# A change to a kernel

A Trainium2 kernel in raw Bass. Each change is traced through the code before it is run; then its result is given, and at the end why.

## The inputs

From the reference program:

~~~python
D_MODEL = 1024
BATCH = 1
SEQ = 512
DEPTH = 2
CONV_CH = D_MODEL // 2
CONV_K = 3
SGU_WIDTH = D_MODEL // 2
SGU_GROUPS = 4
SGU_GROUP_CH = SGU_WIDTH // SGU_GROUPS
CHUNK = 128
ATT_HEADS = 8
HEAD_DIM = 64
ATT_WIDTH = ATT_HEADS * HEAD_DIM
Q_BLOCK = 128
N_BRANCH = 3
D_FF = ((8 * D_MODEL + 3 * 256 - 1) // (3 * 256)) * 256
IN_COLS = 3 * CONV_CH + 2 * SGU_WIDTH + 3 * ATT_WIDTH + N_BRANCH * D_MODEL
EPS = 1e-6
kernel_name = "hybrid_gated_conv_sgu_stickbreaking"
_drawn_inputs = setup_inputs
def setup_inputs(seed: int = 0) -> dict:
    key = jax.random.key(seed)
    ks = jax.random.split(key, 17)
    L, D = DEPTH, D_MODEL
    nrm = lambda k, shape, s: jax.random.normal(k, shape, jnp.float32) * s
    return {
        "x": jax.random.normal(ks[0], (BATCH, SEQ, D), jnp.float32),
        "mix_norm_g": 1.0 + nrm(ks[1], (L, D), 0.02),
        "w_in": nrm(ks[2], (L, D, IN_COLS), D ** -0.5),
        "b_gate": nrm(ks[3], (L, N_BRANCH * D), 0.02),
        "conv_w": nrm(ks[4], (L, CONV_K, CONV_CH), CONV_K ** -0.5),
        "conv_b": nrm(ks[5], (L, CONV_CH), 0.02),
        "sgu_ln_g": 1.0 + nrm(ks[6], (L, SGU_WIDTH), 0.02),
        "sgu_ln_b": nrm(ks[7], (L, SGU_WIDTH), 0.02),
        "sgu_w": nrm(ks[8], (L, SGU_GROUPS, CHUNK, CHUNK), CHUNK ** -0.5),
        "sgu_b": nrm(ks[9], (L, SGU_GROUPS, CHUNK), 0.02),
        "q_norm_g": 1.0 + nrm(ks[10], (L, HEAD_DIM), 0.02),
        "k_norm_g": 1.0 + nrm(ks[11], (L, HEAD_DIM), 0.02),
        "w_branch_out": nrm(ks[12], (L, N_BRANCH, CONV_CH, D), CONV_CH ** -0.5),
        "w_o": nrm(ks[13], (L, D, D), D ** -0.5),
        "ffn_norm_g": 1.0 + nrm(ks[14], (L, D), 0.02),
        "w_gate_up": nrm(ks[15], (L, D, 2 * D_FF), D ** -0.5),
        "w_down": nrm(ks[16], (L, D_FF, D), D_FF ** -0.5),
    }
def setup_inputs(seed=0):
    import zlib
    import numpy as np
    out = dict(_drawn_inputs(seed))
    spreads = {}
    factors = {'b_gate': 7.976,
     'conv_b': 3.722,
     'sgu_ln_g': 8.0,
     'sgu_ln_b': 8.0,
     'sgu_b': 6.004,
     'q_norm_g': 8.0,
     'k_norm_g': 8.0,
     'ffn_norm_g': 2.938}
    for name, (base, spread) in spreads.items():
        noise = np.random.default_rng([zlib.crc32(name.encode()), seed]).standard_normal(out[name].shape)
        drawn = base * np.exp(spread * noise) if base else spread * noise
        out[name] = __import__('jax').numpy.asarray(drawn.astype(out[name].dtype))
    for name, factor in factors.items():
        out[name] = (out[name] * factor).astype(out[name].dtype)
    return out
~~~

## The kernel

This version passes the check below. Parts that the changes do not touch are left out, as marked.

~~~python
from contextlib import ExitStack
import concourse.bass as bass
from concourse import mybir
P = 128
T = 512
NT = T // P
D = 1024
KD = D // P
L = 2
CH = D // 2
KC = CH // P
HD = 64
PAIRS = CH // (2 * HD)
DFF = 2816
KF = DFF // P
PARTS = [(0, 8), (8, 8), (16, 6)]
EPS = 1e-6
MASKED = -1e30
C_B, C_C, C_X, C_U, C_SV, C_Q, C_K, C_V, C_G = [CH * i for i in range(8)] + [8 * CH]
RAW = 4
AHEAD = 3
NB = 4
UP, UA, UM, UO = 10, 8 * 3 + 6, 4 * KD, KD
UF = [2 * n + KD for _, n in PARTS]
B_P, B_A, B_M, B_O = 0, UP, UP + UA, UP + UA + UM
B_F = [B_O + UO, B_O + UO + UF[0], B_O + UO + UF[0] + UF[1]]
UL = B_F[2] + UF[2]
assert UL % RAW == 0
R_GM, R_GF, R_BG, R_CW, R_CB, R_GQ, R_GK, NPAR = 0, 8, 16, 40, 52, 56, 57, 58
Z_BLOCKS = [(0, [0]), (1, [1, 3]), (2, [2])]
Z_AT = {0: 0, 1: 0, 3: 384, 2: 0}
S_AT = {0: 0, 1: 512, 3: 896, 2: 1024}
S_COLS = [(0, 512), (512, 512), (1024, 256)]
M_P, M_PAIR, M_PAIR_LAST = 5, 6, 3
M_LAYER = M_P + (PAIRS - 1) * M_PAIR + M_PAIR_LAST + 1
CHAINS = 2 + 2 * PAIRS
F32 = mybir.dt.float32
F32R = mybir.dt.float32r
ALU = mybir.AluOpType
ACT = mybir.ActivationFunctionType
class Units:
    def __init__(self, quad, off=0):
        self.quad, self.off = quad, off
    def count(self, c, credit=0):
        return self.quad * 4 + (self.off + c + 1 + credit)
    def round(self, c, step=1):
        return self.quad * step + ((self.off + c) // 4 + 1) * step
    def slot(self, c):
        return (self.off + c) % 4
def places(l):
    q = UL // 4
    return {
        "P": Units(l * q),
        "A": lambda j: Units(l * q + (B_A // 4) + j * 2, B_A % 4),
        "M": lambda m: Units(l * q + B_M // 4 + m),
        "O": lambda i: Units(l * q + B_O // 4 + i),
        "GU": lambda p, i: Units(l * q + B_F[p] // 4 + i),
        "WD": lambda p, i: Units(l * q + (B_F[p] + 2 * PARTS[p][1]) // 4 + i),
    }
def build(nc, x, mix_norm_g, w_in, b_gate, conv_w, conv_b, sgu_ln_g, sgu_ln_b, sgu_w, sgu_b,
          q_norm_g, k_norm_g, w_branch_out, w_o, ffn_norm_g, w_gate_up, w_down, out):
    ctx = ExitStack()
    with ctx:
        plan = [(nc.sbuf_base + 31) // 32 * 32]
        def sb(name, shape, dt=F32, at=None):
            size = 4
            for n in shape[1:]:
                size *= n
            if at is None:
                at = plan[0]
                plan[0] += (size + 31) // 32 * 32
            t = nc.alloc_sbuf_tensor_at(name, shape, dt, offset=at)
            offsets[name] = at
            return t
        offsets = {}
        def sem(name):
            return ctx.enter_context(nc.semaphore(name))
# ... lines 78 to 85 left out
        ident_r = sb("ident_r", [P, P], F32R)
        neg_tri = sb("neg_tri", [P, P], F32R)
        neg_ones = sb("neg_ones", [P, P], F32R)
        mask_add = sb("mask_add", [P, P], F32R)
# ... lines 90 to 106 left out
        yc_hi = sb("yc_hi", [P, KC, T], F32R)
        yc_lo = sb("yc_lo", [P, KC, T], F32R)
# ... lines 109 to 120 left out
        QT = sb("QT", [P, T])
        KT = sb("KT", [P, T])
        conv_in = sb("conv_in", [P, 2 + T])
        N0 = sb("N0", [P, T])
        N1 = sb("N1", [P, T])
# ... lines 126 to 128 left out
        q_twice = sb("q_twice", [P, 2, T], F32R)
        k_both = sb("k_both", [P, 2, T], F32R)
        q_lo = sb("q_lo", [P, T], F32R)
        v_hi = sb("v_hi", [P, NT, P], F32R)
        v_lo = sb("v_lo", [P, NT, P], F32R)
        mix_hi = sb("mix_hi", [P, NT, P], F32R)
        mix_lo = sb("mix_lo", [P, NT, P], F32R)
        t_s = sb("t_s", [P, 1280])
        s_hi = sb("s_hi", [P, 1280], F32R)
        s_lo = sb("s_lo", [P, 1280], F32R)
# ... lines 139 to 142 left out
        bank = [ctx.enter_context(nc.psum_tensor(f"bank{i}", [P, T], F32)) for i in range(NB)]
        z = [ctx.enter_context(nc.psum_tensor(f"z{i}", [P, T], F32)) for i in range(3)]
        misc = ctx.enter_context(nc.psum_tensor("misc", [P, T], F32))
# ... lines 146 to 171 left out
        misc_done = sem("misc_done")
        misc_free = sem("misc_free")
# ... lines 174 to 186 left out
        qk_nrm = sem("qk_nrm")
# ... lines 188 to 190 left out
        v_hi_ok = sem("v_hi_ok")
        v_ok = sem("v_ok")
        slab_in = sem("slab_in")
        z_done = sem("z_done")
# ... lines 195 to 199 left out
        a_exp = sem("a_exp")
        a_hi = sem("a_hi")
        a_lo = sem("a_lo")
        yc_hi_ok = sem("yc_hi_ok")
        yc_ok = sem("yc_ok")
        ya_pre = sem("ya_pre")
        ya_hi_ok = sem("ya_hi_ok")
# ... lines 207 to 229 left out
            def cols(w, l, c0, r0=0, kc=KD):
                return w[l].rearrange("(c p) n -> p c n", p=P)[:, r0:r0 + kc, bass.ds(c0, P)]
            def load(at, c, src, kc=KD):
                sp.wait_ge(unit_done, at.count(c))
                sp.dma_start(raw[at.slot(c)][:, 0:kc, :], src).then_inc(raw_full[at.slot(c)], 16)
# ... lines 235 to 263 left out
                def attention_loads(j, last):
                    at = pl["A"](j)
                    order = [C_V + P * j]
                    if not last:
                        order += [C_Q + P * (j + 1), C_K + P * (j + 1)]
                    order += [C_B + P * j, C_C + P * j, C_X + P * j, C_U + P * j, C_G + P * j]
                    for c, c0 in enumerate(order):
                        load(at, c, cols(w_in, l, c0))
# ... lines 272 to 304 left out
            def triangle(t, keep, fill, base, mult, step):
                nc.gpsimd.affine_select(out=t, in_=t, compare_op=keep, fill=fill, base=base,
                                        pattern=[[step, P]], channel_multiplier=mult)
# ... lines 308 to 316 left out
            def square_sum(nth, c):
                pool.wait_ge(x_new, nth + 1)
                dst = sq_sum if c == 0 else sq_one
                nc.gpsimd.tensor_tensor(dst, xT[:, c, :], xT[:, c, :], ALU.mult)
                pool.drain()
                if c:
                    add = nc.gpsimd.tensor_tensor(sq_sum, sq_sum, sq_one, ALU.add)
                    if c == KD - 1:
                        add.then_inc(sq_ok, 1)
                    pool.drain()
            def head_square(nth, src, n_misc=None):
                pool.wait_ge(qk_raw, nth)
                if n_misc is not None:
                    pool.wait_ge(misc_done, n_misc)
                    pool.sem_inc(passed, 1)
                nc.gpsimd.tensor_tensor(S2[:, :], src[:, :], src[:, :], ALU.mult)
                nc.gpsimd.tensor_tensor(sq_hi[:, :], src[:, :], src[:, :], ALU.mult)
                pool.drain()
                nc.gpsimd.tensor_tensor(sq_lo[:, :], S2[:, :], sq_hi[:, :].bitcast(F32), ALU.subtract
                                        ).then_inc(qk_sq, 1)
# ... lines 337 to 358 left out
        def _(pe):
            mm = nc.tensor.matmul
            def unit(at, c, his, los, dsts=None, kc=KD, k0=0, ready=None):
                wh, wl = w_hi[at.slot(c)], w_lo[at.slot(c)]
                dsts = dsts or [bank[at.slot(c)]]
                per = kc // len(dsts)
                def w_hi_passes(k):
                    if ready:
                        pe.wait_ge(ready[0], ready[1] + (k + 1))
                    dst = dsts[k // per]
                    mm(dst[:, :], wh[:, k0 + k, :], his[k], start=(k % per == 0), stop=False)
                    mm(dst[:, :], wh[:, k0 + k, :], los[k], start=False, stop=False)
                def w_lo_pass(k):
                    return mm(dsts[k // per][:, :], wl[:, k0 + k, :], his[k], start=False, stop=(k % per == per - 1))
                pe.wait_ge(bank_free[at.slot(c)], at.round(c))
                pe.wait_ge(hi_done, at.count(c))
                late = 1 if ready else 0
                for k in range(kc - late):
                    w_hi_passes(k)
                pe.wait_ge(lo_done, at.count(c))
                for k in range(kc - late):
                    last = w_lo_pass(k)
                if late:
                    w_hi_passes(kc - 1)
                    last = w_lo_pass(kc - 1)
                last.then_inc(unit_done, 1)
            xh = [xg_hi[:, k, :] for k in range(KD)]
            xl = [xg_lo[:, k, :] for k in range(KD)]
            def turn(dst, src):
                for n in range(4):
                    last = nc.tensor.transpose(dst[:, n * P:(n + 1) * P], src(n), ident[:, :])
                return last
            def four_transposes(n_misc, src, what, value):
                pe.wait_ge(what, value)
                pe.wait_ge(misc_free, n_misc + 1)
                turn(misc, src).then_inc(misc_done, 1)
            def scores(h3, j_pairs, e):
                pe.wait_ge(a_exp, h3 + 3)
                pe.wait_ge(qk_ok, j_pairs * 2 + 2)
                rows = slice(HD * e, HD * e + HD)
                for g, blocks in Z_BLOCKS:
                    for n, i in enumerate(blocks):
                        dst = z[g][:, Z_AT[i]:Z_AT[i] + T - P * i]
                        ks, qs = slice(P * i, P * i + P), slice(P * i, T)
                        mm(dst, k_both[:, e, ks], q_twice[:, e, qs], start=(n == 0), stop=False, skip_group_check=True)
                        mm(dst, k_both[rows, e, ks], q_lo[rows, qs], start=False, stop=False, skip_group_check=True)
                        last = mm(z[g][:, Z_AT[i]:Z_AT[i] + P], ident_r[:, :], mask_add[:, :],
                                  start=False, stop=True, skip_group_check=True)
                    last.then_inc(z_done, 1)
            def cumulate(h3):
                pe.wait_ge(sp_lo, h3 + 3)
                for g, blocks in Z_BLOCKS:
                    for i in blocks:
                        for i2 in range(i, NT):
                            width = T - P * i2
                            at = Z_AT[i] + P * (i2 - i)
                            w = neg_tri if i2 == i else neg_ones
                            for s in (s_hi, s_lo):
                                last = mm(z[g][:, at:at + width], w[:, :], s[:, S_AT[i2]:S_AT[i2] + width],
                                          start=False, stop=(i2 == NT - 1), skip_group_check=True)
                    last.then_inc(cum_done, 1)
            def attend(h3, n_misc, v_count):
                pe.wait_ge(a_lo, h3 + 3)
                pe.wait_ge(v_ok, v_count)
                pe.wait_ge(misc_free, n_misc + 1)
                for i in range(NT):
                    width = T - P * i
                    dst = misc[:, P * i:T]
                    a = slice(S_AT[i], S_AT[i] + width)
                    mm(dst, v_hi[:, i, :], s_hi[:, a], start=(i == 0), stop=False, skip_group_check=True)
                    mm(dst, v_hi[:, i, :], s_lo[:, a], start=False, stop=False, skip_group_check=True)
                    last = mm(dst, v_lo[:, i, :], s_hi[:, a], start=False, stop=(i == NT - 1), skip_group_check=True)
                last.then_inc(misc_done, 1)
            def head_squares(n_misc, nth):
                pe.wait_ge(qk_sq, nth)
                pe.wait_ge(misc_free, n_misc + 1)
                mm(misc[:, :], head_ones[:, :], sq_hi[:, :], start=True, stop=False)
                mm(misc[:, :], head_ones[:, :], sq_lo[:, :], start=False, stop=True).then_inc(misc_done, 1)
            def row_squares(nth):
                pe.wait_ge(sq_ok, nth)
                mm(bank_sq[:, :], neg_ones[:, :].bitcast(F32), sq_sum, start=True, stop=True).then_inc(sq_done, 1)
            def mix(n_misc, j, n_slab):
                pe.wait_ge(slab_in, n_slab)
                pe.wait_ge(misc_free, n_misc + 1)
                for n in range(NT):
                    dst = misc[:, n * P:(n + 1) * P]
                    wh = sw_hi[:, bass.ds(j, 1), :].rearrange("p a t -> p (a t)")
                    wl = sw_lo[:, bass.ds(j, 1), :].rearrange("p a t -> p (a t)")
                    mm(dst, mix_hi[:, n, :], wh, start=True, stop=False)
                    mm(dst, mix_hi[:, n, :], wl, start=False, stop=False)
                    last = mm(dst, mix_lo[:, n, :], wh, start=False, stop=True)
                last.then_inc(misc_done, 1)
# ... lines 451 to 463 left out
            with pe.Fori(0, L) as l:
# ... lines 465 to 490 left out
                def pair(j, last, m0):
                    at = pl["A"](j)
                    h3 = l * 24 + j * 6
                    pairs = l * PAIRS + j
                    scores(h3, pairs, 0)
                    unit(at, 0, xh, xl)
                    unit(at, 1, xh, xl)
                    four_transposes(m0, lambda n: N0[:, n * P:(n + 1) * P], v_raw, pairs + 1)
                    unit(at, 2, xh, xl)
                    cumulate(h3)
                    if last:
                        unit(at, 3, xh, xl)
                        attend(h3, m0 + 1, pairs + 1)
                        scores(h3 + 3, pairs, 1)
                        unit(at, 4, xh, xl)
                        mix(m0 + 2, j, (pairs + 1) * 32)
                        unit(at, 5, xh, xl)
                        return
                    head_squares(m0 + 1, l * 8 + (j * 2 + 3))
                    unit(at, 3, xh, xl)
                    attend(h3, m0 + 2, pairs + 1)
                    scores(h3 + 3, pairs, 1)
                    unit(at, 4, xh, xl)
                    head_squares(m0 + 3, l * 8 + (j * 2 + 4))
                    unit(at, 5, xh, xl)
                    mix(m0 + 4, j, (pairs + 1) * 32)
                    unit(at, 6, xh, xl)
                    cumulate(h3 + 3)
                    unit(at, 7, xh, xl)
                    attend(h3 + 3, m0 + 5, pairs + 1)
                with pe.Fori(0, PAIRS - 1) as j:
                    pair(j, False, m0 + j * M_PAIR)
                m0 = m0 + (PAIRS - 1) * M_PAIR
# ... lines 524 to 530 left out
                def merge(m, first):
# ... lines 532 to 534 left out
                        cumulate(l * 24 + 21)
                    unit(at, 1, xh, xl)
                    if first:
                        attend(l * 24 + 21, m0, (l + 1) * PAIRS)
                        pe.wait_ge(ya_ok, l * KC + KC)
                        pe.wait_ge(yb_ok, l * KC + KC)
                    pe.wait_ge(yb_bank_free, l * KD + m + 1)
                    unit(at, 2, abh, abl, [bank[at.slot(2)], bank_yb])
                    if first:
                        pe.wait_ge(yc_ok, l * 8 + 8)
                    unit(at, 3, ch, cl, kc=KC)
                merge(0, True)
# ... lines 547 to 554 left out
                def gate_up(p, i, first=False):
                    at = pl["GU"](p, i)
                    for c in range(4):
                        unit(at, c, xh, xl, ready=(xg_ok, l * (2 * KD) + KD) if first and c == 0 else None)
                        if first and c == 1:
                            row_squares(l * 2 + 2)
# ... lines 561 to 577 left out
        def _(act):
            af = nc.scalar.activation
            def split_hi(at, c, kc=KD):
                act.wait_ge(raw_full[at.slot(c)], at.round(c, 16))
                af(w_hi[at.slot(c)][:, 0:kc, :], raw[at.slot(c)][:, 0:kc, :], ACT.Copy).then_inc(hi_done, 1)
            def rms_chain(nth, src, count, freed=None):
                act.wait_ge(chain_done, nth + 1)
                op = af(N0[:, :], src[:, :], ACT.Identity, scale=1.0 / count, bias=eps[:, 0:1])
                if freed is not None:
                    op.then_inc(freed, 1)
                act.drain()
                af(N1[:, :], N0[:, :], ACT.Ln)
                act.drain()
                af(N1[:, :], N1[:, :], ACT.Exp, scale=-0.5)
                act.drain()
                af(N2, N1[:, :], ACT.Square).then_inc(chain, 1)
            def xg_round(n_new, c, gain):
                act.wait_ge(x_new, n_new)
                af(xg_hi[:, c, :], xT[:, c, :], ACT.Copy, scale=gain).then_inc(xg_hi_ok, 1)
            def q_round():
                for e in range(2):
                    own = slice(HD * e, HD * e + HD)
                    for rows in (slice(0, HD), slice(HD, P)):
                        last = af(q_twice[rows, e, :], QT[own, :], ACT.Copy)
                last.then_inc(qk_hi, 1)
            def k_round():
                for e in range(2):
                    own = slice(HD * e, HD * e + HD)
                    last = af(k_both[own, e, :], KT[own, :], ACT.Copy)
                last.then_inc(qk_hi, 1)
            def ln_exp_table():
                act.preload_act_table_set("natural_log_exp_and_others")
            def softplus_logs(h3):
                for g, (a, n) in enumerate(S_COLS):
                    act.wait_ge(z_done, h3 + (g + 1))
                    af(t_s[:, a:a + n], z[g][:, 0:n], ACT.Abs)
                act.drain()
                for g, (a, n) in enumerate(S_COLS):
                    af(t_s[:, a:a + n], t_s[:, a:a + n], ACT.Exp, scale=-1.0)
                act.drain()
                for g, (a, n) in enumerate(S_COLS):
                    af(t_s[:, a:a + n], t_s[:, a:a + n], ACT.Ln, bias=1.0).then_inc(z_ln, 1)
            def softplus_hi(h3):
                for g, (a, n) in enumerate(S_COLS):
                    act.wait_ge(sp_ok, h3 + (g + 1))
                    af(s_hi[:, a:a + n], t_s[:, a:a + n], ACT.Copy).then_inc(sp_hi, 1)
            def attention_exp(h3):
                for g, (a, n) in enumerate(S_COLS):
                    act.wait_ge(cum_done, h3 + (g + 1))
                    af(t_s[:, a:a + n], z[g][:, 0:n], ACT.Exp).then_inc(a_exp, 1)
                act.drain()
                for g, (a, n) in enumerate(S_COLS):
                    af(s_hi[:, a:a + n], t_s[:, a:a + n], ACT.Copy).then_inc(a_hi, 1)
            def yc_round(n_misc, j, e):
                rows = slice(HD * e, HD * e + HD)
                act.wait_ge(misc_done, n_misc + 1)
                af(yc_hi[rows, bass.ds(j, 1), :].rearrange("p a t -> p (a t)"), misc[rows, :], ACT.Copy).then_inc(yc_hi_ok, 1)
            def ln_round(l, n):
                act.wait_ge(ln_pre, l * NT + n + 1)
                af(yb_hi[:, :, n * P:(n + 1) * P], (S0, S1)[n % 2][:, :].rearrange("p (g c) -> p g c", g=KC),
                   ACT.Copy).then_inc(ln_hi, 1)
            act.wait_ge(consts, 1)
            start = Units(0)
            act.wait_ge(par_ok, 1)
            for c in range(KD):
                act.wait_ge(x_turned, c + 1)
                af(xg_hi[:, c, :], bank[c % NB][:, :], ACT.Copy, scale=gain0[:, c:c + 1]).then_inc(xg_hi_ok, 1)
                af(xT[:, c, :], bank[c % NB][:, :], ACT.Copy).then_inc(x_new, 1)
                if c == KD - AHEAD:
                    split_hi(start, 0)
            for c in range(1, AHEAD):
                split_hi(start, c)
            with act.Fori(0, L) as l:
# ... lines 651 to 665 left out
                def keep_tokens(c, src):
                    return af(v_tok[:, :, c * P:(c + 1) * P], src[:, :].rearrange("p (n c) -> p n c", n=NT),
                              ACT.Copy)
# ... lines 669 to 684 left out
                af(ln_t[:, :], ln_r[:, :], ACT.Square).then_inc(ln_chain, 1)
                act.wait_ge(misc_done, m0 + 3)
                rms_chain(nchain + 1, misc, HD, misc_free)
                split_hi(at, 9)
                act.wait_ge(qk_nrm, l * 8 + 1)
                q_round()
                act.wait_ge(misc_done, m0 + 4)
                rms_chain(nchain + 2, misc, HD, misc_free)
                ln_round(l, 0)
                split_hi(at, 10)
                act.wait_ge(qk_nrm, l * 8 + 2)
                k_round()
                ln_round(l, 1)
                ln_round(l, 2)
                split_hi(at, 11)
                act.wait_ge(misc_done, m0 + 5)
                af(sw_hi[:, :, :], misc[:, :].rearrange("p (g t) -> p g t", g=KC), ACT.Copy).then_inc(sw_hi_ok, 1)
                ln_round(l, 3)
                split_hi(at, 12)
                m0 = m0 + M_P
                def pair(j, last, m0):
                    at = pl["A"](j)
                    h3 = l * 24 + j * 6
                    pairs = l * PAIRS + j
                    def flat(t):
                        return t[:, bass.ds(j, 1), :].rearrange("p a t -> p (a t)")
                    def mix_slabs():
                        act.wait_ge(ln_ok, l * 4 + 4)
                        act.wait_ge(misc_done, m0 - 1)
                        for dst, src in ((mix_hi, yb_hi), (mix_lo, yb_lo)):
                            act.dma_start(dst[:, :, :].bitcast(F32),
                                          src[:, bass.ds(j, 1), :].rearrange("p a (n c) -> p (a n) c", n=NT).bitcast(F32)
                                          ).then_inc(slab_in, 16)
                    def ya_round():
                        act.wait_ge(ya_pre, pairs + 1)
                        af(flat(ya_hi), S1[:, :], ACT.Copy).then_inc(ya_hi_ok, 1)
                    def gelu_u():
                        act.wait_ge(u_raw, pairs + 1)
                        af(S2[:, :], S2[:, :], ACT.Gelu).then_inc(u_ok, 1)
                    def yb_round():
                        act.wait_ge(yb_pre, pairs + 1)
                        act.sem_inc(passed, 1)
                        af(flat(yb_hi), N0[:, :], ACT.Copy).then_inc(yb_hi_ok, 1)
                    softplus_logs(h3)
                    softplus_hi(h3)
                    split_hi(at, 3)
                    mix_slabs()
                    split_hi(at, 4)
                    act.wait_ge(misc_done, m0 + 1)
                    af(v_hi[:, :, :], misc[:, :].rearrange("p (n c) -> p n c", n=NT), ACT.Copy).then_inc(v_hi_ok, 1)
                    split_hi(at, 5)
                    attention_exp(h3)
                    if last:
                        split_hi(at, 6)
                        yc_round(m0 + 1, j, 0)
                        softplus_logs(h3 + 3)
                        split_hi(at, 7)
                        softplus_hi(h3 + 3)
                        ya_round()
                        split_hi(at, 8)
# ... lines 745 to 748 left out
                    nch = l * CHAINS + (j * 2 + 3)
                    act.wait_ge(misc_done, m0 + 2)
                    rms_chain(nch, misc, HD, misc_free)
                    split_hi(at, 6)
                    yc_round(m0 + 2, j, 0)
                    softplus_logs(h3 + 3)
                    act.wait_ge(qk_nrm, l * 8 + (j * 2 + 3))
                    q_round()
                    split_hi(at, 7)
                    softplus_hi(h3 + 3)
                    act.wait_ge(misc_done, m0 + 4)
                    rms_chain(nch + 1, misc, HD, misc_free)
                    split_hi(at, 8)
                    act.wait_ge(qk_nrm, l * 8 + (j * 2 + 4))
                    k_round()
                    ya_round()
                    split_hi(at, 9)
                    attention_exp(h3 + 3)
                    gelu_u()
                    split_hi(at, 10)
                    yb_round()
                    ln_exp_table()
                    yc_round(m0 + 5, j, 1)
                ln_exp_table()
                with act.Fori(0, PAIRS - 1) as j:
                    pair(j, False, m0 + j * M_PAIR)
# ... lines 775 to 779 left out
                def merge(m, first):
                    at = pl["M"](m)
                    nm = l * KD + m
                    def sigmoid(s, gate, bias):
                        af(s[:, :], gate, ACT.Sigmoid, bias=par[:, bass.ds(m + (R_BG + bias * KD), 1)]).then_inc(g_sig, 1)
                    split_hi(at, 3, KC)
                    if first:
# ... lines 787 to 794 left out
                    act.wait_ge(g_raw, nm * 2 + 2)
                    sigmoid(S2, S2[:, :], 2)
                    if first:
                        yc_round(m0, PAIRS - 1, 1)
                    split_hi(at, 5)
                    split_hi(at, 6)
                    act.wait_ge(merged, nm + 2)
                    af(mid_hi[:, bass.ds(m, 1), :].rearrange("p a t -> p (a t)"), N0[:, :], ACT.Copy).then_inc(mid_hi_ok, 1)
                merge(0, True)
                with act.Fori(1, KD) as m:
                    merge(m, False)
                with act.Fori(0, 2) as i:
                    for c in range(4):
                        split_hi(pl["O"](i), c + 3)
                        xg_round(l * (2 * KD) + (i * 4 + (KD + c + 1)), bass.ds(i * 4 + c, 1),
                                 par[:, bass.ds(i * 4 + (R_GF + c), 1)])
                def gate_up(p, i, first=False):
                    at = pl["GU"](p, i)
                    f0 = PARTS[p][0]
# ... lines 814 to 845 left out
        def _(dve):
            tt, ts, stt = nc.vector.tensor_tensor, nc.vector.tensor_scalar, nc.vector.scalar_tensor_tensor
            copy = nc.vector.tensor_copy
            def split_lo(at, c, kc=KD):
                dve.wait_ge(hi_done, at.count(c))
                r, h, w = raw[at.slot(c)], w_hi[at.slot(c)], w_lo[at.slot(c)]
                tt(w[:, 0:kc, :], r[:, 0:kc, :], h[:, 0:kc, :].bitcast(F32), ALU.subtract).then_inc(lo_done, 1)
            def scaled(at, c, dst):
                dve.wait_ge(unit_done, at.count(c, RAW))
                return tt(dst, bank[at.slot(c)][:, :], rstd[:, :], ALU.mult).then_inc(bank_free[at.slot(c)], 1)
            def newton(nth, dst):
                dve.wait_ge(chain, nth + 1)
                stt(N2, N0[:, :], -0.5, N2, ALU.mult, ALU.mult)
                dve.drain()
                stt(dst, N2, 1.5, N1[:, :], ALU.add, ALU.mult).then_inc(chain_done, 1)
                dve.drain()
            def softplus_sum(h3):
                for g, (a, n) in enumerate(S_COLS):
                    dve.wait_ge(z_ln, h3 + (g + 1))
                    stt(t_s[:, a:a + n], z[g][:, 0:n], 0.0, t_s[:, a:a + n], ALU.max, ALU.add).then_inc(sp_ok, 1)
            def softplus_lo(h3):
                for g, (a, n) in enumerate(S_COLS):
                    dve.wait_ge(sp_hi, h3 + (g + 1))
                    tt(s_lo[:, a:a + n], t_s[:, a:a + n], s_hi[:, a:a + n].bitcast(F32), ALU.subtract).then_inc(sp_lo, 1)
            def attention_lo(h3):
                for g, (a, n) in enumerate(S_COLS):
                    dve.wait_ge(a_hi, h3 + (g + 1))
                    tt(s_lo[:, a:a + n], t_s[:, a:a + n], s_hi[:, a:a + n].bitcast(F32), ALU.subtract).then_inc(a_lo, 1)
            def yc_rest(nth, j, e):
                rows = slice(HD * e, HD * e + HD)
                dve.wait_ge(yc_hi_ok, nth + 1)
                flat = lambda t: t[rows, bass.ds(j, 1), :].rearrange("p a t -> p (a t)")
                tt(flat(yc_lo), misc[rows, :], flat(yc_hi).bitcast(F32), ALU.subtract).then_inc(yc_ok, 1)
                dve.drain()
                dve.sem_inc(misc_free, 1)
            def head_norm(nth_chain, s, gain):
                newton(nth_chain, N1[:, :])
                stt(s[:, :], s[:, :], gain, N1[:, :], ALU.mult, ALU.mult).then_inc(qk_nrm, 1)
            def q_rest(n_qk):
                dve.wait_ge(qk_hi, n_qk)
                for e in range(2):
                    own = slice(HD * e, HD * e + HD)
                    last = tt(q_lo[own, :], QT[own, :], q_twice[own, e, :].bitcast(F32), ALU.subtract)
                last.then_inc(qk_ok, 1)
            def k_rest(n_qk):
                dve.wait_ge(qk_hi, n_qk)
                for e in range(2):
                    own, other = slice(HD * e, HD * e + HD), slice(HD * (1 - e), HD * (1 - e) + HD)
                    last = tt(k_both[other, e, :], KT[own, :], k_both[own, e, :].bitcast(F32), ALU.subtract)
                last.then_inc(qk_ok, 1)
# ... lines 896 to 930 left out
            with dve.Fori(0, L) as l:
# ... lines 932 to 935 left out
                def layer_norm(n):
                    e = (S0, S1)[n % 2]
                    if n >= 2:
                        dve.drain()
                    stt(e[:, :], v_tok[:, n, :], ln_mv[:, n, 0:1], ln_g[:, :], ALU.subtract, ALU.mult)
                    dve.drain()
                    stt(e[:, :], e[:, :], ln_rstd[:, n:n + 1], ln_b[:, :], ALU.mult, ALU.add).then_inc(ln_pre, 1)
                def layer_norm_lo(n):
                    dve.wait_ge(ln_hi, l * 4 + n + 1)
                    tt(yb_lo[:, :, n * P:(n + 1) * P], (S0, S1)[n % 2][:, :].rearrange("p (g c) -> p g c", g=KC),
                       yb_hi[:, :, n * P:(n + 1) * P].bitcast(F32), ALU.subtract).then_inc(ln_ok, 1)
# ... lines 947 to 989 left out
                scaled(at, 7, gates[:, 5, :])
                head_norm(nchain + 2, KT, par[:, R_GK:R_GK + 1])
                layer_norm(1)
                layer_norm_lo(0)
                split_lo(at, 10)
                scaled(at, 8, gates[:, 6, :])
                k_rest(l * 8 + 2)
                layer_norm(2)
                layer_norm_lo(1)
                layer_norm(3)
                split_lo(at, 11)
# ... lines 1001 to 1010 left out
                def pair(j, last, m0):
# ... lines 1012 to 1015 left out
                    def flat(t):
                        return t[:, j1, :].rearrange("p a t -> p (a t)")
                    def tap(k):
                        return par[:, bass.ds(j + (R_CW + 4 * k), 1)]
                    def convolution():
                        dve.drain()
                        tt(conv_in[:, 2:2 + T], S1[:, :], S2[:, :], ALU.mult)
                        dve.drain()
                        ts(S1[:, :], conv_in[:, 2:2 + T], tap(2), par[:, bass.ds(j + R_CB, 1)], ALU.mult, ALU.add)
                        dve.drain()
                        stt(S1[:, :], conv_in[:, 1:1 + T], tap(1), S1[:, :], ALU.mult, ALU.add)
                        dve.drain()
                        stt(S1[:, :], conv_in[:, 0:T], tap(0), S1[:, :], ALU.mult, ALU.add)
                        dve.drain()
                        tt(S1[:, :], S1[:, :], S0[:, :], ALU.mult).then_inc(ya_pre, 1)
                    def ya_rest():
                        dve.wait_ge(ya_hi_ok, pairs + 1)
                        tt(flat(ya_lo), S1[:, :], flat(ya_hi).bitcast(F32), ALU.subtract).then_inc(ya_ok, 1)
                    def yb_rest():
                        dve.wait_ge(yb_hi_ok, pairs + 1)
                        tt(flat(yb_lo), N0[:, :], flat(yb_hi).bitcast(F32), ALU.subtract).then_inc(yb_ok, 1)
                    def v_rest():
                        dve.wait_ge(v_hi_ok, pairs + 1)
                        tt(v_lo[:, :, :], misc[:, :].rearrange("p (n c) -> p n c", n=NT), v_hi[:, :, :].bitcast(F32),
                           ALU.subtract).then_inc(v_ok, 1)
                        dve.drain()
                        dve.sem_inc(misc_free, 1)
                    softplus_sum(h3)
                    softplus_lo(h3)
                    scaled(at, 0, N0[:, :])
                    dve.drain()
                    dve.sem_inc(v_raw, 1)
                    split_lo(at, 3)
                    if last:
                        scaled(at, 1, S0[:, :])
                        split_lo(at, 4)
# ... lines 1052 to 1054 left out
                        attention_lo(h3)
                        scaled(at, 3, S2[:, :])
                        split_lo(at, 6)
                        yc_rest(l * 8 + j * 2, j, 0)
                        softplus_sum(h3 + 3)
                        convolution()
                        softplus_lo(h3 + 3)
                        scaled(at, 4, S2[:, :])
# ... lines 1063 to 1083 left out
                    head_norm(nch, QT, par[:, R_GQ:R_GQ + 1])
                    scaled(at, 3, S0[:, :])
                    split_lo(at, 6)
                    yc_rest(l * 8 + j * 2, j, 0)
                    softplus_sum(h3 + 3)
                    q_rest(l * 8 + (j * 2 + 3))
                    scaled(at, 4, S1[:, :])
                    split_lo(at, 7)
# ... lines 1092 to 1098 left out
                    scaled(at, 6, S2[:, :])
                    dve.drain()
                    dve.sem_inc(u_raw, 1)
                    ya_rest()
                    split_lo(at, 9)
                    attention_lo(h3 + 3)
                    scaled(at, 7, flat(gates))
                    with_u(pairs)
                    split_lo(at, 10)
                    yb_rest()
                    yc_rest(l * 8 + (j * 2 + 1), j, 1)
                def mixed(n_misc, j1):
                    dve.wait_ge(misc_done, n_misc + 1)
                    b = sgu_bias[:, j1, :].broadcast_to([P, NT, P])
                    tt(N0[:, :].rearrange("p (n t) -> p n t", n=NT), misc[:, :].rearrange("p (n t) -> p n t", n=NT),
                       b, ALU.add).then_inc(misc_free, 1)
                def with_u(pairs):
                    dve.drain()
                    dve.wait_ge(u_ok, pairs + 1)
                    tt(N0[:, :], N0[:, :], S2[:, :], ALU.mult).then_inc(yb_pre, 1)
                with dve.Fori(0, PAIRS - 1) as j:
                    pair(j, False, m0 + j * M_PAIR)
# ... lines 1121 to 1123 left out
                def merge(m, first):
# ... lines 1125 to 1135 left out
                    dve.drain()
                    dve.sem_inc(g_raw, 1)
                    if first:
                        yc_rest(l * 8 + 7, PAIRS - 1, 1)
                    else:
                        split_lo(at, 4)
                    dve.wait_ge(g_sig, nm * 3 + 2)
                    dve.wait_ge(unit_done, at.count(2, RAW))
                    tt(N0[:, :], bank[at.slot(2)][:, :], S0[:, :], ALU.mult).then_inc(bank_free[at.slot(2)], 1)
                    tt(N1[:, :], bank_yb[:, :], S1[:, :], ALU.mult).then_inc(yb_bank_free, 1)
                    dve.drain()
                    tt(N0[:, :], N0[:, :], N1[:, :], ALU.add)
# ... lines 1148 to 1150 left out
                    dve.wait_ge(unit_done, at.count(3, RAW))
                    tt(N1[:, :], bank[at.slot(3)][:, :], S2[:, :], ALU.mult).then_inc(bank_free[at.slot(3)], 1)
                    dve.drain()
                    tt(N0[:, :], N0[:, :], N1[:, :], ALU.add).then_inc(merged, 1)
                    dve.wait_ge(mid_hi_ok, l * (KD + KF) + m + 1)
                    tt(mid_lo[:, m1, :].rearrange("p a t -> p (a t)"), N0[:, :],
# ... lines 1157 to 1161 left out
                def renew(at, c, i, prep, gain_row=0, news=0):
                    dve.wait_ge(unit_done, at.count(c, RAW))
                    xc = bass.ds(i * 4 + c, 1)
                    xs = xT[:, xc, :].rearrange("p a t -> p (a t)")
                    tt(xs, xs, bank[at.slot(c)][:, :], ALU.add).then_inc(bank_free[at.slot(c)], 1)
                    if prep:
                        dve.drain()
                        dve.sem_inc(x_new, 1)
                        dve.wait_ge(xg_hi_ok, news + (i * 4 + (c + 1)))
                        stt(xg_lo[:, xc, :].rearrange("p a t -> p (a t)"), xs, par[:, bass.ds(i * 4 + (gain_row + c), 1)],
                            xg_hi[:, xc, :].rearrange("p a t -> p (a t)").bitcast(F32), ALU.mult, ALU.subtract
                            ).then_inc(xg_ok, 1)
# ... lines 1174 to 1217 left out
def kernel(**inputs):
# ... lines 1219 to 1225 left out
    for name in names:
        a = np.ascontiguousarray(inputs[name])
        arrays[f"in_{name}"] = a
        args.append(nc.dram_tensor(f"in_{name}", a.shape, mybir.dt.from_np(a.dtype), kind="ExternalInput").ap())
    out = nc.dram_tensor("out_x", (1, T, D), F32, kind="ExternalOutput").ap()
# ... lines 1231 to 1234 left out
~~~

## The check

Each version is built for the chip and then run in the instruction-level simulator with its race detector on. The run must end, and the outputs must be finite and agree with the reference within bounds. A version can fail by a data race, a semaphore race, a deadlock, NaN or inf, wrong values, a read of memory that it has not written, or a refusal by the build. The simulator fills memory that was never written with NaN and refuses most reads of bytes that still belong to an earlier tile.

## Change 1, to the kernel above

~~~diff
--- before.py
+++ after.py
@@ -129,8 +129,7 @@
         q_twice = sb("q_twice", [P, 2, T], F32R)
         k_both = sb("k_both", [P, 2, T], F32R)
         q_lo = sb("q_lo", [P, T], F32R)
-        v_hi = sb("v_hi", [P, NT, P], F32R)
-        v_lo = sb("v_lo", [P, NT, P], F32R)
+        v_both = sb("v_both", [P, NT * 2, 2, HD], F32R)
         mix_hi = sb("mix_hi", [P, NT, P], F32R)
         mix_lo = sb("mix_lo", [P, NT, P], F32R)
         t_s = sb("t_s", [P, 1280])
@@ -200,6 +199,8 @@
         a_exp = sem("a_exp")
         a_hi = sem("a_hi")
         a_lo = sem("a_lo")
+        yc_half_ok = sem("yc_half_ok")
+        yc_sum = sem("yc_sum")
         yc_hi_ok = sem("yc_hi_ok")
         yc_ok = sem("yc_ok")
         ya_pre = sem("ya_pre")
@@ -402,9 +403,10 @@
                         ks, qs = slice(P * i, P * i + P), slice(P * i, T)
                         mm(dst, k_both[:, e, ks], q_twice[:, e, qs], start=(n == 0), stop=False, skip_group_check=True)
                         mm(dst, k_both[rows, e, ks], q_lo[rows, qs], start=False, stop=False, skip_group_check=True)
-                        last = mm(z[g][:, Z_AT[i]:Z_AT[i] + P], ident_r[:, :], mask_add[:, :],
-                                  start=False, stop=True, skip_group_check=True)
-                    last.then_inc(z_done, 1)
+                    first = [Z_AT[i] // P for i in blocks]
+                    dst = z[g][:, :].rearrange("p (b q) -> p b q", q=P)[:, first[0]::(first[-1] - first[0]) or NT, :]
+                    mm(dst, ident_r[:, :], mask_add[:, :].rearrange("p (a q) -> p a q", a=1).broadcast_to([P, len(first), P]),
+                       start=False, stop=True, skip_group_check=True).then_inc(z_done, 1)
             def cumulate(h3):
                 pe.wait_ge(sp_lo, h3 + 3)
                 for g, blocks in Z_BLOCKS:
@@ -417,7 +419,7 @@
                                 last = mm(z[g][:, at:at + width], w[:, :], s[:, S_AT[i2]:S_AT[i2] + width],
                                           start=False, stop=(i2 == NT - 1), skip_group_check=True)
                     last.then_inc(cum_done, 1)
-            def attend(h3, n_misc, v_count):
+            def attend(h3, n_misc, v_count, e):
                 pe.wait_ge(a_lo, h3 + 3)
                 pe.wait_ge(v_ok, v_count)
                 pe.wait_ge(misc_free, n_misc + 1)
@@ -425,9 +427,10 @@
                     width = T - P * i
                     dst = misc[:, P * i:T]
                     a = slice(S_AT[i], S_AT[i] + width)
-                    mm(dst, v_hi[:, i, :], s_hi[:, a], start=(i == 0), stop=False, skip_group_check=True)
-                    mm(dst, v_hi[:, i, :], s_lo[:, a], start=False, stop=False, skip_group_check=True)
-                    last = mm(dst, v_lo[:, i, :], s_hi[:, a], start=False, stop=(i == NT - 1), skip_group_check=True)
+                    mm(dst, v_both[:, 2 * i + e, :, :].rearrange("p a d -> p (a d)"), s_hi[:, a],
+                       start=(i == 0), stop=(i == NT - 1), skip_group_check=True)
+                    last = mm(misc[0:HD, P * i:T], v_both[:, 2 * i + e, 0, :], s_lo[:, a],
+                              start=False, stop=(i == NT - 1), skip_group_check=True)
                 last.then_inc(misc_done, 1)
             def head_squares(n_misc, nth):
                 pe.wait_ge(qk_sq, nth)
@@ -500,7 +503,7 @@
                     cumulate(h3)
                     if last:
                         unit(at, 3, xh, xl)
-                        attend(h3, m0 + 1, pairs + 1)
+                        attend(h3, m0 + 1, pairs + 1, 0)
                         scores(h3 + 3, pairs, 1)
                         unit(at, 4, xh, xl)
                         mix(m0 + 2, j, (pairs + 1) * 32)
@@ -508,7 +511,7 @@
                         return
                     head_squares(m0 + 1, l * 8 + (j * 2 + 3))
                     unit(at, 3, xh, xl)
-                    attend(h3, m0 + 2, pairs + 1)
+                    attend(h3, m0 + 2, pairs + 1, 0)
                     scores(h3 + 3, pairs, 1)
                     unit(at, 4, xh, xl)
                     head_squares(m0 + 3, l * 8 + (j * 2 + 4))
@@ -517,7 +520,7 @@
                     unit(at, 6, xh, xl)
                     cumulate(h3 + 3)
                     unit(at, 7, xh, xl)
-                    attend(h3 + 3, m0 + 5, pairs + 1)
+                    attend(h3 + 3, m0 + 5, pairs + 1, 1)
                 with pe.Fori(0, PAIRS - 1) as j:
                     pair(j, False, m0 + j * M_PAIR)
                 m0 = m0 + (PAIRS - 1) * M_PAIR
@@ -535,7 +538,7 @@
                         cumulate(l * 24 + 21)
                     unit(at, 1, xh, xl)
                     if first:
-                        attend(l * 24 + 21, m0, (l + 1) * PAIRS)
+                        attend(l * 24 + 21, m0, (l + 1) * PAIRS, 1)
                         pe.wait_ge(ya_ok, l * KC + KC)
                         pe.wait_ge(yb_ok, l * KC + KC)
                     pe.wait_ge(yb_bank_free, l * KD + m + 1)
@@ -628,14 +631,18 @@
                 act.drain()
                 for g, (a, n) in enumerate(S_COLS):
                     af(s_hi[:, a:a + n], t_s[:, a:a + n], ACT.Copy).then_inc(a_hi, 1)
-            def yc_round(n_misc, j, e):
+            def yc_half(n_misc):
+                act.wait_ge(misc_done, n_misc + 1)
+                af(N1[0:HD, :], misc[HD:P, :], ACT.Copy).then_inc(yc_half_ok, 1)
+            def yc_round(nth, j, e):
                 rows = slice(HD * e, HD * e + HD)
-                act.wait_ge(misc_done, n_misc + 1)
-                af(yc_hi[rows, bass.ds(j, 1), :].rearrange("p a t -> p (a t)"), misc[rows, :], ACT.Copy).then_inc(yc_hi_ok, 1)
+                act.wait_ge(yc_sum, nth + 1)
+                af(yc_hi[rows, bass.ds(j, 1), :].rearrange("p a t -> p (a t)"), N1[rows, :], ACT.Copy).then_inc(yc_hi_ok, 1)
             def ln_round(l, n):
                 act.wait_ge(ln_pre, l * NT + n + 1)
                 af(yb_hi[:, :, n * P:(n + 1) * P], (S0, S1)[n % 2][:, :].rearrange("p (g c) -> p g c", g=KC),
                    ACT.Copy).then_inc(ln_hi, 1)
+            ln_exp_table()
             act.wait_ge(consts, 1)
             start = Units(0)
             act.wait_ge(par_ok, 1)
@@ -691,9 +698,9 @@
                 act.wait_ge(misc_done, m0 + 4)
                 rms_chain(nchain + 2, misc, HD, misc_free)
                 ln_round(l, 0)
-                split_hi(at, 10)
                 act.wait_ge(qk_nrm, l * 8 + 2)
                 k_round()
+                split_hi(at, 10)
                 ln_round(l, 1)
                 ln_round(l, 2)
                 split_hi(at, 11)
@@ -731,13 +738,14 @@
                     mix_slabs()
                     split_hi(at, 4)
                     act.wait_ge(misc_done, m0 + 1)
-                    af(v_hi[:, :, :], misc[:, :].rearrange("p (n c) -> p n c", n=NT), ACT.Copy).then_inc(v_hi_ok, 1)
+                    af(v_both[:, :, 0, :], misc[:, :].rearrange("p (n c) -> p n c", c=HD), ACT.Copy).then_inc(v_hi_ok, 1)
                     split_hi(at, 5)
                     attention_exp(h3)
                     if last:
                         split_hi(at, 6)
-                        yc_round(m0 + 1, j, 0)
+                        yc_half(m0 + 1)
                         softplus_logs(h3 + 3)
+                        yc_round(l * 8 + j * 2, j, 0)
                         split_hi(at, 7)
                         softplus_hi(h3 + 3)
                         ya_round()
@@ -750,25 +758,28 @@
                     act.wait_ge(misc_done, m0 + 2)
                     rms_chain(nch, misc, HD, misc_free)
                     split_hi(at, 6)
-                    yc_round(m0 + 2, j, 0)
+                    yc_half(m0 + 2)
                     softplus_logs(h3 + 3)
+                    yc_round(l * 8 + j * 2, j, 0)
                     act.wait_ge(qk_nrm, l * 8 + (j * 2 + 3))
                     q_round()
                     split_hi(at, 7)
                     softplus_hi(h3 + 3)
                     act.wait_ge(misc_done, m0 + 4)
+                    act.wait_ge(yc_ok, l * 8 + (j * 2 + 1))
                     rms_chain(nch + 1, misc, HD, misc_free)
                     split_hi(at, 8)
                     act.wait_ge(qk_nrm, l * 8 + (j * 2 + 4))
                     k_round()
-                    ya_round()
                     split_hi(at, 9)
                     attention_exp(h3 + 3)
+                    ya_round()
                     gelu_u()
                     split_hi(at, 10)
                     yb_round()
                     ln_exp_table()
-                    yc_round(m0 + 5, j, 1)
+                    yc_half(m0 + 5)
+                    yc_round(l * 8 + (j * 2 + 1), j, 1)
                 ln_exp_table()
                 with act.Fori(0, PAIRS - 1) as j:
                     pair(j, False, m0 + j * M_PAIR)
@@ -795,7 +806,8 @@
                     act.wait_ge(g_raw, nm * 2 + 2)
                     sigmoid(S2, S2[:, :], 2)
                     if first:
-                        yc_round(m0, PAIRS - 1, 1)
+                        yc_half(m0)
+                        yc_round(l * 8 + 7, PAIRS - 1, 1)
                     split_hi(at, 5)
                     split_hi(at, 6)
                     act.wait_ge(merged, nm + 2)
@@ -871,13 +883,16 @@
                 for g, (a, n) in enumerate(S_COLS):
                     dve.wait_ge(a_hi, h3 + (g + 1))
                     tt(s_lo[:, a:a + n], t_s[:, a:a + n], s_hi[:, a:a + n].bitcast(F32), ALU.subtract).then_inc(a_lo, 1)
+            def yc_add(nth, e):
+                dve.wait_ge(yc_half_ok, nth + 1)
+                tt(N1[HD * e:HD * e + HD, :], N1[0:HD, :], misc[0:HD, :], ALU.add).then_inc(yc_sum, 1)
+                dve.drain()
+                dve.sem_inc(misc_free, 1)
             def yc_rest(nth, j, e):
                 rows = slice(HD * e, HD * e + HD)
                 dve.wait_ge(yc_hi_ok, nth + 1)
                 flat = lambda t: t[rows, bass.ds(j, 1), :].rearrange("p a t -> p (a t)")
-                tt(flat(yc_lo), misc[rows, :], flat(yc_hi).bitcast(F32), ALU.subtract).then_inc(yc_ok, 1)
-                dve.drain()
-                dve.sem_inc(misc_free, 1)
+                tt(flat(yc_lo), N1[rows, :], flat(yc_hi).bitcast(F32), ALU.subtract).then_inc(yc_ok, 1)
             def head_norm(nth_chain, s, gain):
                 newton(nth_chain, N1[:, :])
                 stt(s[:, :], s[:, :], gain, N1[:, :], ALU.mult, ALU.mult).then_inc(qk_nrm, 1)
@@ -990,11 +1005,11 @@
                 scaled(at, 7, gates[:, 5, :])
                 head_norm(nchain + 2, KT, par[:, R_GK:R_GK + 1])
                 layer_norm(1)
+                k_rest(l * 8 + 2)
                 layer_norm_lo(0)
                 split_lo(at, 10)
+                layer_norm(2)
                 scaled(at, 8, gates[:, 6, :])
-                k_rest(l * 8 + 2)
-                layer_norm(2)
                 layer_norm_lo(1)
                 layer_norm(3)
                 split_lo(at, 11)
@@ -1036,15 +1051,15 @@
                         tt(flat(yb_lo), N0[:, :], flat(yb_hi).bitcast(F32), ALU.subtract).then_inc(yb_ok, 1)
                     def v_rest():
                         dve.wait_ge(v_hi_ok, pairs + 1)
-                        tt(v_lo[:, :, :], misc[:, :].rearrange("p (n c) -> p n c", n=NT), v_hi[:, :, :].bitcast(F32),
+                        tt(v_both[:, :, 1, :], misc[:, :].rearrange("p (n c) -> p n c", c=HD), v_both[:, :, 0, :].bitcast(F32),
                            ALU.subtract).then_inc(v_ok, 1)
                         dve.drain()
                         dve.sem_inc(misc_free, 1)
-                    softplus_sum(h3)
-                    softplus_lo(h3)
                     scaled(at, 0, N0[:, :])
                     dve.drain()
                     dve.sem_inc(v_raw, 1)
+                    softplus_sum(h3)
+                    softplus_lo(h3)
                     split_lo(at, 3)
                     if last:
                         scaled(at, 1, S0[:, :])
@@ -1055,8 +1070,9 @@
                         attention_lo(h3)
                         scaled(at, 3, S2[:, :])
                         split_lo(at, 6)
+                        yc_add(l * 8 + j * 2, 0)
+                        softplus_sum(h3 + 3)
                         yc_rest(l * 8 + j * 2, j, 0)
-                        softplus_sum(h3 + 3)
                         convolution()
                         softplus_lo(h3 + 3)
                         scaled(at, 4, S2[:, :])
@@ -1084,8 +1100,9 @@
                     head_norm(nch, QT, par[:, R_GQ:R_GQ + 1])
                     scaled(at, 3, S0[:, :])
                     split_lo(at, 6)
+                    yc_add(l * 8 + j * 2, 0)
+                    softplus_sum(h3 + 3)
                     yc_rest(l * 8 + j * 2, j, 0)
-                    softplus_sum(h3 + 3)
                     q_rest(l * 8 + (j * 2 + 3))
                     scaled(at, 4, S1[:, :])
                     split_lo(at, 7)
@@ -1099,13 +1116,14 @@
                     scaled(at, 6, S2[:, :])
                     dve.drain()
                     dve.sem_inc(u_raw, 1)
-                    ya_rest()
                     split_lo(at, 9)
                     attention_lo(h3 + 3)
+                    ya_rest()
                     scaled(at, 7, flat(gates))
                     with_u(pairs)
                     split_lo(at, 10)
                     yb_rest()
+                    yc_add(l * 8 + (j * 2 + 1), 1)
                     yc_rest(l * 8 + (j * 2 + 1), j, 1)
                 def mixed(n_misc, j1):
                     dve.wait_ge(misc_done, n_misc + 1)
@@ -1136,7 +1154,9 @@
                     dve.drain()
                     dve.sem_inc(g_raw, 1)
                     if first:
+                        yc_add(l * 8 + 7, 1)
                         yc_rest(l * 8 + 7, PAIRS - 1, 1)
+                        dve.drain()
                     else:
                         split_lo(at, 4)
                     dve.wait_ge(g_sig, nm * 3 + 2)
~~~

### Trace

1. Hunks in order.
   - SBUF: `v_hi`/`v_lo` become `v_both` [P, 8, 2, 64], the same 4096 bytes per partition.
   - Semaphores `yc_half_ok`, `yc_sum` are added.
   - `scores`: one mask matmul per z bank, with a strided dst.
   - `attend` takes `e`: a 128-column stationary, then a 64-column one into `misc[0:HD]`. Its callers pass 0 or 1.
   - ACT: `yc_half` copies `misc[64:128]` to `N1[0:64]`, and `yc_round` reads `N1`. A table preload is added at the start. `k_round` goes before `split_hi(at, 10)`. `v_both` is written, `yc_half` calls are placed, a `yc_ok` wait is added, and `ya_round` moves later.
   - DVE: `yc_add` writes `N1` and frees `misc`; `yc_rest` reads `N1`. `k_rest`, `layer_norm(2)`, `scaled(at, 0)` and `ya_rest` move. A drain is added in merge.

2. Mask matmul. Group 0: `first` = [0], step `0 or NT` = 4, so `0::4` gives block 0. Group 1: `Z_AT` 0 and 384 give [0, 3], step 3, and `0::3` over four blocks gives 0 and 3. Group 2: [0] again. The moving operand is 128 or 256 columns, matching dst. `start=False` follows the score matmuls that set those columns' bits, so it adds. Each z bank gets one `z_done`, as before. Sound.

3. `v_both` layout. `misc` viewed with `c=HD` has n = 0..7, and token block i, head e is column 128i + 64e, so n = 2i + e. That is the index `attend` uses. Hi parts go to plane 0 and lo parts to plane 1, and `v_ok` follows both. Every byte has a writer before PE reads it.

4. `attend` sums. The first matmul at i = 0 starts over all 512 columns and 128 partitions: rows 0..63 get v_hi·s_hi and rows 64..127 get v_lo·s_hi. The second adds v_hi·s_lo to rows 0..63. On later i the bits are already set, so everything adds; the Trainium skill's PSUM page says a matmul without `first_mm` accumulates where the bit is set. Adding the two halves restores the three-term product. `stop` has no effect on the data.

5. Operand legality. `yc_add` takes one SBUF input at partition 0 and one PSUM input at partition 0, and writes partition 0 or 64. One PSUM tensor input is allowed, and the SBUF input has no second SBUF input to disagree with. `yc_half` reads partition 64 and writes partition 0 on ACT, just as `q_round` moves rows between halves.

6. Semaphore counts. `yc_half` and `yc_add` run once per head, so nth = l*8 + 2j + e matches. For the last pair's head 1 nth = l*8 + 7 and j = 3, consistent. `misc_free` still rises once per head, now after `yc_add`, and neither `yc_round` nor `yc_rest` touches `misc` any more.

7. Deadlock over moved lines. DVE runs `yc_add`, `softplus_sum`, `yc_rest`; ACT runs `yc_half`, `softplus_logs`, `yc_round`. Each wait between these two looks back at an earlier line of the other engine. `ya_round` after `attention_exp(h3 + 3)` pairs with `ya_rest` after `attention_lo`. `k_round` needs `qk_nrm`, issued before `k_rest`. `scaled(at, 0)` first needs unit 0, which PE runs after `scores`. No cycle is seen.

8. `N1` is newly shared. Who else uses it in the non-last pair? ACT `rms_chain(nch, misc, HD, misc_free)` writes `N1` and raises `chain`. DVE `head_norm(nch, QT, ...)` then runs `newton(nth_chain, N1[:, :])`, whose second `stt` reads and writes `N1`, and finally `stt(s, s, gain, N1)`, which raises `qk_nrm`. Next on ACT come `split_hi(at, 6)` and `yc_half(m0 + 2)`, which overwrites `N1[0:64]`. Does any wait of `yc_half` imply that `head_norm` has finished?

9. Waits of `yc_half(m0 + 2)`: `misc_done` >= m0 + 3, which is `attend(h3, m0 + 2, ...)`. That PE step waits for three things.
   - `a_lo` >= h3 + 3, from `attention_lo(h3)`. On DVE it must precede `yc_add`, and only `scaled(at, 3)` and `split_lo(at, 6)` lie between `head_norm` and `yc_add`, so it stands before `head_norm` even though its line is left out.
   - `v_ok`, from `v_rest`. That must precede `head_norm` too, because `head_squares(m0 + 1)` needs the `misc` it frees.
   - `misc_free` >= m0 + 3, whose last increment is attached to the first op of `rms_chain`, the `Identity` into `N0`, before `N1` is even written.

10. Other PE work before `attend` is `unit(at, 3)`. Its bank was last freed by the unit four earlier, unit 7 of the previous pair (for j = 0, the last projection unit before the pairs). Its `lo_done` comes from `split_lo(at, 3)`, near the start of the pair. Neither follows this `head_norm`. `split_hi(at, 6)` waits on a raw load, and the load waits only for unit 2 to be done. So nothing orders ACT after the DVE steps.

11. Does ACT wait for the norm elsewhere? `act.wait_ge(qk_nrm, l * 8 + (j * 2 + 3))` stands after `softplus_logs` and `yc_round`, later than `yc_half`. `chain_done` is next waited for in `rms_chain(nch + 1)`. The old `yc_round` at this place wrote only `yc_hi`, so nothing was needed there before. At j = 0, l = 0: chain is raised, DVE may still be between the two `stt`s, PE may complete `attend`, and `yc_half` writes rows 0..63 of `N1` while DVE reads and writes those same rows. Write against read and write against write, unordered.

12. Remaining `N1` uses. `rms_chain(nch + 1)` waits for `yc_ok`, covering `yc_rest` of head 0. `yc_half(m0 + 5)` comes after the `qk_nrm` wait for K, so that norm is finished. In the last pair there is no Q/K norm beside `yc_half(m0 + 1)`. In merge, DVE's own drain and `yc_hi_ok` stand before `tt(N1, ...)`. These close.

13. Forecast. Layout, sums and counts hold. The unordered overwrite of `N1[0:64]` by `yc_half(m0 + 2)` against `head_norm(nch, QT, ...)` occurs in every non-last pair and depends only on printed waits. PE's `attend` may usually take longer than the norm, so values could stay right, yet a race detector looking for an ordering edge would find none. A data race is expected first.

Verdict before the run: it fails with a data race (chance of passing: 9 in 100).

### Result

The version failed with a data race.

~~~text
RaceCondition: Single-core race (core 0)
WRITE(N1_104) without proper synchronization with prior op READ(N1_104) which is DVE instruction #99, but this WRITE is only synchronized with DVE instructions through #96.
Prior Instruction I-5208 : DVE TensorScalarPtr out=[dt.float32@QT_100_set:[[512, 128], [1, 512]]] in=[dt.float32@QT_100_set:[[512, 128], [1, 512]], dt.float32@par_75_set+56:[[64, 128], [1, 1]], dt.float32@N1_104_set:[[512, 128], [1, 512]]] op0=AluOpType.mult reverse0=False op1=AluOpType.mult reverse1=False apply_transpose=False is_tensor_scalar_addr=False is_scalar_tensor_tensor=True is_tensor_tensor_scan=False negate_second_output=False  update:S[qk_nrm]++1
Current Instruction I-4030 : ACT Activation wait:S[misc_done]>=R[Activation_tmp_4027] out=[dt.float32@N1_104_set:[[512, 64], [1, 512]]] in=[dt.float32@misc_set+32768:[[512, 64], [1, 512]], 0, 1, 0] func=ActivationFunctionType.Copy  update:S[yc_half_ok]++1
~~~

## Trying a fix

Steps 8 to 11 found this fault. I-4030 is the ACT Copy of `yc_half(m0 + 2)` into `N1[0:64]`; I-5208, DVE instruction #99, is the last `stt` of `head_norm(nch, QT, ...)`, raising `qk_nrm`. ACT is synchronized only through #96. The existing `qk_nrm` wait must precede `yc_half`.

~~~diff
--- before.py
+++ after.py
@@ -759,8 +759,8 @@
                     rms_chain(nch, misc, HD, misc_free)
                     split_hi(at, 6)
+                    act.wait_ge(qk_nrm, l * 8 + (j * 2 + 3))
                     yc_half(m0 + 2)
                     softplus_logs(h3 + 3)
                     yc_round(l * 8 + j * 2, j, 0)
-                    act.wait_ge(qk_nrm, l * 8 + (j * 2 + 3))
                     q_round()
                     split_hi(at, 7)
~~~

The wait counts the increment on the final read of `N1` in `head_norm`, so both `stt`s precede the overwrite. `q_round` stays behind it. DVE raises `qk_nrm` before `yc_add`, and the norm needs only the `chain` that ACT raised earlier, so no cycle appears. No count or space changes. The other `yc_half` calls are ordered by `v_ok`, `misc_free` or the K norm's wait. The remaining risk is a second race among moved lines whose neighbours are left out. Chance of passing: 86 in 100.

The patched version passed the check.

The run confirms that moving the `qk_nrm` wait removes the race and that values, counts and waits hold in the simulator; the patched version was not run on a chip. The patch cures the fault and keeps every part of the change. It gives up the overlap of the Q norm with `yc_half(m0 + 2)` and the `softplus_logs(h3 + 3)` behind it. The cause's "must precede" is too strong: a PE wait on the same count before `attend` would also order the copy. The forecast's claim about the other `yc_half` calls rests partly on left-out lines of the last pair and merge.

## Why change 1 failed

The rule comes from the message (a write needs a synchronised path from the prior read) and from the Trainium skill's architecture page: engines meet only through semaphores, and unsynced access is a real hazard. Before the change, `yc_round` wrote only `yc_hi` here, and `q_round` stood behind the `qk_nrm` wait.

On a chip. A chip has the same gap and could scale rows 0..63 of QT by the low-part sums that `yc_half` copies from `misc[HD:P, :]`. That was not run.

The trace in hindsight. The forecast was right, by the real cause. Steps 8 to 11 decided it, and they hold. Step 9 placed `attention_lo(h3)` and `v_rest` by inference, their pair lines being left out; the run does not contradict it. Step 12 closed the last pair partly on left-out lines. The patched version, differing only by the moved wait, settles in the simulator the doubts on layout, strided mask, counts and deadlock. Step 13's guess that `attend` outlasts the norm was not measured.

To carry over. When a change stages a result in a scratch tile such as `N1` that another engine still uses for a different chain, check that a wait before the new write follows that chain's last access to the tile, read or write, not merely an early release such as `misc_free` on its first op.
